# Token-tile loop and work buffers of the MoE overflow path

A Trainium2 kernel in Tile, reviewed for correctness before it was run.

## The reference

~~~python
import jax, jax.numpy as jnp
from jax import lax
import numpy as np
D_MODEL = 1024
BATCH = 1
SEQ = 256
DEPTH = 2
CHUNK = 64
N_MIXERS = 2
N_GLA_LAYERS = (DEPTH + 1) // 2
N_LRU_LAYERS = DEPTH // 2
EPS = 1e-6
GLA_HEADS = 4
GLA_DK = D_MODEL // 2 // GLA_HEADS
GLA_DV = D_MODEL // GLA_HEADS
GLA_QK = GLA_HEADS * GLA_DK
GLA_VD = GLA_HEADS * GLA_DV
GLA_GATE_RANK = 16
GLA_GATE_TAU = 16.0
GLA_IN = 2 * GLA_QK + 2 * GLA_VD + GLA_GATE_RANK
LRU_WIDTH = D_MODEL
LRU_BLOCKS = 4
LRU_BLOCK_W = LRU_WIDTH // LRU_BLOCKS
CONV_W = 4
LRU_C = 8.0
N_EXPERTS = 16
N_GROUPS = 4
EXPERTS_PER_GROUP = N_EXPERTS // N_GROUPS
TOP_K = 2
D_EXPERT = 512
kernel_name = "hybrid_gla_rglru_grouped_moe_adaln"
def rmsnorm(x, g):
    x32 = x.astype(jnp.float32)
    inv = lax.rsqrt(jnp.mean(x32 * x32, axis=-1, keepdims=True) + EPS)
    return (x32 * inv).astype(x.dtype) * g
def modulate(h, shift, scale):
    return h * (1 + scale[:, None]) + shift[:, None]
def gla_mixer(h, w_in, w_gate_up, b_gate, norm_g, w_out):
    B, S, _ = h.shape
    N = S // CHUNK
    proj = h @ w_in
    q, k, v, g, a_lr = jnp.split(
        proj, [GLA_QK, 2 * GLA_QK, 2 * GLA_QK + GLA_VD, 2 * GLA_QK + 2 * GLA_VD], axis=-1)
    log_a = jax.nn.log_sigmoid((a_lr @ w_gate_up + b_gate).astype(jnp.float32)) / GLA_GATE_TAU
    def chunked(t, d):
        return t.reshape(B, N, CHUNK, GLA_HEADS, d)
    q = chunked(q, GLA_DK) * (GLA_DK ** -0.5)
    k = chunked(k, GLA_DK)
    v = chunked(v, GLA_DV)
    cum = jnp.cumsum(chunked(log_a, GLA_DK), axis=2)
    total = cum[:, :, -1]
    k_dec = k * jnp.exp(total[:, :, None] - cum).astype(k.dtype)
    gamma = jnp.exp(total).astype(h.dtype)
    def step(s_prev, xs):
        qn, kn, vn, gn = xs
        inter = jnp.einsum('bchk,bhkv->bchv', qn * gn[:, None], s_prev)
        scores = jnp.einsum('bchk,bshk->bhcs', qn, kn)
        intra = jnp.einsum('bhcs,bshv->bchv', scores, vn)
        s_new = gn[..., None] * s_prev + jnp.einsum('bshk,bshv->bhkv', kn, vn)
        return s_new, inter + intra
    s0 = jnp.zeros((B, GLA_HEADS, GLA_DK, GLA_DV), h.dtype)
    xs = (jnp.moveaxis(q, 1, 0), jnp.moveaxis(k_dec, 1, 0),
          jnp.moveaxis(v, 1, 0), jnp.moveaxis(gamma, 1, 0))
    _, o = lax.scan(step, s0, xs)
    o = jnp.moveaxis(o, 0, 1).reshape(B, S, GLA_HEADS, GLA_DV)
    o = rmsnorm(o, norm_g) * jax.nn.silu(g).reshape(B, S, GLA_HEADS, GLA_DV)
    return o.reshape(B, S, GLA_VD) @ w_out
def lru_mixer(h, w_in, conv_w, conv_b, w_r, b_r, w_i, b_i, lam, w_out):
    B, S, _ = h.shape
    proj = h @ w_in
    gate_br, xb = jnp.split(proj, 2, axis=-1)
    xp = jnp.pad(xb, ((0, 0), (CONV_W - 1, 0), (0, 0)))
    xc = conv_b + sum(xp[:, j:j + S] * conv_w[j] for j in range(CONV_W))
    xg = xc.reshape(B, S, LRU_BLOCKS, LRU_BLOCK_W)
    r = jax.nn.sigmoid(jnp.einsum('bshi,hij->bshj', xg, w_r) + b_r).reshape(B, S, LRU_WIDTH)
    i = jax.nn.sigmoid(jnp.einsum('bshi,hij->bshj', xg, w_i) + b_i).reshape(B, S, LRU_WIDTH)
    log_a = (-LRU_C * r.astype(jnp.float32)) * jax.nn.softplus(-lam.astype(jnp.float32))
    a = jnp.exp(log_a)
    mult = jnp.sqrt(-jnp.expm1(2.0 * log_a))
    b = (xc * i).astype(jnp.float32) * mult
    def combine(left, right):
        a1, b1 = left
        a2, b2 = right
        return a1 * a2, a2 * b1 + b2
    _, hs = lax.associative_scan(combine, (a, b), axis=1)
    y = hs.astype(h.dtype) * jax.nn.gelu(gate_br)
    return y @ w_out
def grouped_moe(h, router_w, router_bias, w_gate, w_up, w_down):
    B, S, D = h.shape
    t = h.reshape(-1, D)
    scores = jax.nn.sigmoid((t @ router_w).astype(jnp.float32))
    sel = scores + router_bias.astype(jnp.float32)
    grouped = sel.reshape(-1, N_GROUPS, EXPERTS_PER_GROUP)
    group_score = lax.top_k(grouped, TOP_K)[0].sum(-1)
    grp = jnp.argmax(group_score, axis=-1)
    in_group = jnp.take_along_axis(grouped, grp[:, None, None], axis=1)[:, 0]
    _, local = lax.top_k(in_group, TOP_K)
    expert_idx = grp[:, None] * EXPERTS_PER_GROUP + local
    w = jnp.take_along_axis(scores, expert_idx, axis=1)
    w = w / jnp.sum(w, axis=-1, keepdims=True)
    combine = jnp.sum(jax.nn.one_hot(expert_idx, N_EXPERTS, dtype=jnp.float32) * w[..., None], axis=1)
    combine = combine.astype(t.dtype)
    out = jnp.zeros_like(t)
    for e in range(N_EXPERTS):
        he = jax.nn.silu(t @ w_gate[e]) * (t @ w_up[e])
        out = out + combine[:, e:e + 1] * (he @ w_down[e])
    return out.reshape(B, S, D)
def setup_inputs(seed: int = 0) -> dict:
    key = jax.random.key(seed)
    ks = iter(jax.random.split(key, 40))
    f32 = jnp.float32
    def nrm(shape, scale):
        return jax.random.normal(next(ks), shape, f32) * scale
    def gain(shape):
        return 1.0 + nrm(shape, 0.05)
    D = D_MODEL
    p = {}
    p["x"] = nrm((BATCH, SEQ, D), 1.0)
    p["c"] = nrm((BATCH, D), 1.0)
    p["gla_w_in"] = nrm((N_GLA_LAYERS, D, GLA_IN), D ** -0.5)
    p["gla_w_gate_up"] = nrm((N_GLA_LAYERS, GLA_GATE_RANK, GLA_QK), GLA_GATE_RANK ** -0.5)
    p["gla_b_gate"] = nrm((N_GLA_LAYERS, GLA_QK), 0.1)
    p["gla_norm_g"] = gain((N_GLA_LAYERS, GLA_DV))
    p["gla_w_out"] = nrm((N_GLA_LAYERS, GLA_VD, D), GLA_VD ** -0.5)
    p["lru_w_in"] = nrm((N_LRU_LAYERS, D, 2 * LRU_WIDTH), D ** -0.5)
    p["lru_conv_w"] = nrm((N_LRU_LAYERS, CONV_W, LRU_WIDTH), CONV_W ** -0.5)
    p["lru_conv_b"] = nrm((N_LRU_LAYERS, LRU_WIDTH), 0.02)
    p["lru_w_r"] = nrm((N_LRU_LAYERS, LRU_BLOCKS, LRU_BLOCK_W, LRU_BLOCK_W), LRU_BLOCK_W ** -0.5)
    p["lru_b_r"] = nrm((N_LRU_LAYERS, LRU_BLOCKS, LRU_BLOCK_W), 0.02)
    p["lru_w_i"] = nrm((N_LRU_LAYERS, LRU_BLOCKS, LRU_BLOCK_W, LRU_BLOCK_W), LRU_BLOCK_W ** -0.5)
    p["lru_b_i"] = nrm((N_LRU_LAYERS, LRU_BLOCKS, LRU_BLOCK_W), 0.02)
    u = jax.random.uniform(next(ks), (N_LRU_LAYERS, LRU_WIDTH), f32, 0.9, 0.999)
    a_base = u ** (1.0 / LRU_C)
    p["lru_lambda"] = jnp.log(a_base) - jnp.log1p(-a_base)
    p["lru_w_out"] = nrm((N_LRU_LAYERS, LRU_WIDTH, D), LRU_WIDTH ** -0.5)
    p["router_w"] = nrm((D, N_EXPERTS), D ** -0.5)
    p["router_bias"] = nrm((N_EXPERTS,), 0.01)
    p["moe_w_gate"] = nrm((DEPTH, N_EXPERTS, D, D_EXPERT), D ** -0.5)
    p["moe_w_up"] = nrm((DEPTH, N_EXPERTS, D, D_EXPERT), D ** -0.5)
    p["moe_w_down"] = nrm((DEPTH, N_EXPERTS, D_EXPERT, D), D_EXPERT ** -0.5)
    p["norm_mix_g"] = gain((DEPTH, D))
    p["norm_ffn_g"] = gain((DEPTH, D))
    p["ada_w"] = nrm((DEPTH, D, 6 * D), 0.5 * D ** -0.5)
    p["ada_b"] = nrm((DEPTH, 6 * D), 0.02)
    p["final_norm_g"] = gain((D,))
    return p
def reference(x, c, gla_w_in, gla_w_gate_up, gla_b_gate, gla_norm_g, gla_w_out,
              lru_w_in, lru_conv_w, lru_conv_b, lru_w_r, lru_b_r, lru_w_i, lru_b_i,
              lru_lambda, lru_w_out, router_w, router_bias, moe_w_gate, moe_w_up,
              moe_w_down, norm_mix_g, norm_ffn_g, ada_w, ada_b, final_norm_g):
    cond = jax.nn.silu(c)
    for i in range(DEPTH):
        sh1, sc1, g1, sh2, sc2, g2 = jnp.split(cond @ ada_w[i] + ada_b[i], 6, axis=-1)
        h = modulate(rmsnorm(x, norm_mix_g[i]), sh1, sc1)
        j = i // N_MIXERS
        if i % N_MIXERS == 0:
            mix = gla_mixer(h, gla_w_in[j], gla_w_gate_up[j], gla_b_gate[j],
                            gla_norm_g[j], gla_w_out[j])
        else:
            mix = lru_mixer(h, lru_w_in[j], lru_conv_w[j], lru_conv_b[j], lru_w_r[j],
                            lru_b_r[j], lru_w_i[j], lru_b_i[j], lru_lambda[j], lru_w_out[j])
        x = x + g1[:, None] * mix
        h = modulate(rmsnorm(x, norm_ffn_g[i]), sh2, sc2)
        x = x + g2[:, None] * grouped_moe(h, router_w, router_bias,
                                          moe_w_gate[i], moe_w_up[i], moe_w_down[i])
    return rmsnorm(x, final_norm_g)
_drawn_inputs = setup_inputs
def setup_inputs(seed=0):
    import zlib
    import numpy as np
    out = dict(_drawn_inputs(seed))
    spreads = {}
    factors = {'lru_conv_b': 2.69, 'lru_b_r': 64.0, 'lru_b_i': 8.0}
    for name, (base, spread) in spreads.items():
        noise = np.random.default_rng([zlib.crc32(name.encode()), seed]).standard_normal(out[name].shape)
        drawn = base * np.exp(spread * noise) if base else spread * noise
        out[name] = __import__('jax').numpy.asarray(drawn.astype(out[name].dtype))
    for name, factor in factors.items():
        out[name] = (out[name] * factor).astype(out[name].dtype)
    return out
~~~

## The kernel before

This version passed the check below.

Parts that the change does not touch are left out, as marked.

~~~python
from contextlib import ExitStack
import concourse.bass as bass
import concourse.tile as tile
from concourse import mybir
from concourse.bass import ds
F32 = mybir.dt.float32
I32 = mybir.dt.int32
AF = mybir.ActivationFunctionType
OP = mybir.AluOpType
AX = mybir.AxisListType
PSUM = bass.MemoryType.PSUM
P = 128
D = 1024
S = 256
NM = S // P
DE = 512
NE = 16
NG = 4
EPS = 1e-6
BIG = 1e30
FAR = 4096.0
UNITS = [
# ... lines 23 to 30 left out
NS = 2
ND = NE - NS
SLOTS = 18
HALVES = [slice(0, 512), slice(512, 1024)]
TAIL = [(slice(0, 512), 0), (slice(512, 768), 0), (slice(768, 1024), 1024)]
FILL = 400
class Stream:
# ... lines 38 to 44 left out
    def ahead(self, n):
        while len(self.tiles) < min(n, len(self.fns)):
            if not getattr(self.fns[len(self.tiles)], "known", lambda: True)():
                break
            t = self.pool.tile([P, 2048], F32, name="w")
# ... lines 50 to 59 left out
def trunk(ctx, tc, I, out):
    nc = tc.nc
    V, A, G, T = nc.vector, nc.scalar, nc.gpsimd, nc.tensor
    cst = ctx.enter_context(tc.tile_pool(name="cst", bufs=1))
    ring = ctx.enter_context(tc.tile_pool(name="ring", bufs=SLOTS))
    wk = ctx.enter_context(tc.tile_pool(name="wk", bufs=1))
    sm = ctx.enter_context(tc.tile_pool(name="sm", bufs=2))
    pp = ctx.enter_context(tc.tile_pool(name="pp", bufs=8, space=PSUM))
    stream = Stream(ring, SLOTS - 5)
    def bank():
        return pp.tile([P, 512], F32, name="ps")
    def big(name):
        return ring.tile([P, 2048], F32, name="w")
    def mid(name):
        return wk.tile([P, 1024], F32, name="mid", tag="mid", bufs=3)
    def s2(name):
        return sm.tile([P, 512], F32, name="s2", tag="s2", bufs=5)
    x = cst.tile([P, NM, D], F32, name="x")
    cond = cst.tile([P, 8], F32, name="cond")
# ... lines 79 to 81 left out
    tab = cst.tile([P, 512], F32, name="tab")
    V.memset(tab, 0.0)
    ADA_B, NORM, FINAL, GLA_G = 0, 24, 32, 34
# ... lines 85 to 90 left out
    ident = cst.tile([P, P], F32, name="ident")
    one = cst.tile([P, 1], F32, name="one")
    ones = one.to_broadcast([P, P])
    after = s2("after")[:, 0:P]
    strict = cst.tile([P, P], F32, name="strict")
    chunk3 = cst.tile([P, 3], F32, name="chunk")
    chunk, e16 = chunk3[:, 0:2], chunk3[:, 2:3]
    iot2 = cst.tile([P, 2 * P], F32, name="iot")
    iot = iot2[:, 0:P]
    pid = cst.tile([P, 1], F32, name="pid")
# ... lines 101 to 110 left out
    half = cst.tile([P, 16], F32, name="half")
    V.memset(half, -0.5)
    putab = cst.tile([P, 8], F32, name="putab")
    G.iota(putab, pattern=[[P, 8]], base=0, channel_multiplier=1, allow_small_or_imprecise_dtypes=True)
    utab = cst.tile([P, 4], F32, name="utab")
    G.iota(utab, pattern=[[2 * P, 4]], base=P, channel_multiplier=0, allow_small_or_imprecise_dtypes=True)
    desc = cst.tile([P, 16], F32, name="desc")
    V.tensor_scalar(desc, iot[:, 0:16], -1.0, 16.0, op0=OP.mult, op1=OP.add)
    low = cst.tile([P, 4, 4], F32, name="low")
# ... lines 120 to 122 left out
    rtab = cst.tile([P, 3, ND], F32, name="rtab")
    bc = cst.tile([P, 2, NE], F32, name="bc")
    be, ce = bc[:, 0], bc[:, 1]
    bc0 = cst.tile([P, 2, NE], F32, name="bc0")
# ... lines 127 to 138 left out
    rw = cst.tile([P, 8, NE], F32, name="rw")
    G.dma_start(rw.rearrange("p (h j) e -> p h (j e)", j=4), I["router_w"].rearrange("(h p j) e -> p h (j e)", p=P, j=4))
    rows = cst.tile([1, NE], F32, name="rows")
# ... lines 142 to 147 left out
    G.dma_start(cvr[56:64], I["lru_lambda"][0].rearrange("(c p) -> c p", p=P))
    low_rank = mid("alr")
    alr, wa, gtab = low_rank[:, 0:S], low_rank[:, S:2 * S].rearrange("p (j e) -> p j e", e=32), low_rank[:, 512:1024]
    V.memset(low_rank[:, S:1024], 0.0)
# ... lines 152 to 156 left out
    rb = cst.tile([P, NE], F32, name="rb")
# ... lines 158 to 239 left out
    tabT = cst.tile([P, 4, 64], F32, name="tabT")
# ... lines 241 to 244 left out
    ngT = cst.tile([P, 2], F32, name="ngT")
# ... lines 246 to 250 left out
    def fill(n=1):
        for _ in range(min(n, len(jobs))):
# ... lines 253 to 255 left out
            acc = dst[:, hf * 512:(hf + 1) * 512] if wide else sm.tile([P, 512], F32, name="acc", bufs=2)
# ... lines 257 to 270 left out
    def fill_now(acc=None):
        l, which, hf, dst, gain = jobs.pop(0)
        r = ADA_B + l * 12 + which * 2 + hf
        if acc is None:
            acc = sm.tile([P, 512], F32, name="acc", bufs=2)
# ... lines 276 to 301 left out
    def scale_shift(l, i, by_half=False):
        g = cst.tile([P, 8], F32, name=f"gs{l}{i}")
        s = cst.tile([P, 8], F32, name=f"sh{l}{i}")
# ... lines 305 to 308 left out
    def gate_vec(l, i):
        g = wk.tile([P, D], F32, name="gate", bufs=2)
# ... lines 311 to 314 left out
    def rsqrt(ss):
        r = sm.tile([P, 1], F32, name="rstd")
# ... lines 317 to 326 left out
    def rsqrt2(ss):
        r = sm.tile([P, NM], F32, name="rstd2", bufs=1)
# ... lines 329 to 332 left out
    def stats(m):
        ss = sm.tile([P, 2], F32, name="ss")
# ... lines 335 to 337 left out
    def new_h():
        return wk.tile([P, NM, D], F32, name="h"), big("hT").rearrange("p (k t) -> p k t", k=8)
# ... lines 340 to 380 left out
    def out_route(l, yT, gate, gs, rest=None, last=None):
# ... lines 382 to 384 left out
        R = route_begin()
# ... lines 386 to 402 left out
        with tc.manual_schedule(engines={T.engine}):
# ... lines 404 to 417 left out
            if late:
                accs = mid("acc")
                fill_now(accs[:, 0:512])
            else:
# ... lines 422 to 448 left out
    def gla(gs):
# ... lines 450 to 453 left out
        v = big("v").rearrange("p (m n) -> p m n", m=2)
        la = mid("la").rearrange("p (m n) -> p m n", m=2)
        ed = mid("ed").rearrange("p (m n) -> p m n", m=2)
        def bend(b):
            settle()
# ... lines 459 to 509 left out
        gam = sm.tile([P, 16], F32, name="gam", bufs=1)
        A.activation(gam, psg[:, 0:16], AF.Exp, scale=1.0 / 16.0)
        kd = h[:, :, 0:512]
        for m in range(NM):
            V.tensor_mul(kd[:, m], pst[2][m], ed[:, m])
        qT = mid("qT").rearrange("p (h t) -> p h t", h=4)
        w = get2()
        for hd in range(4):
# ... lines 518 to 549 left out
        def o_part(m):
            pso = [bank(), bank()]
            ss = sm.tile([P, 4], F32, name="ss4")
# ... lines 553 to 600 left out
    def lru_consts():
        cv = cst.tile([P, 64], F32, name="cv")
# ... lines 603 to 606 left out
        e = sm.tile([P, 8], F32, name="lc_e", bufs=1)
        s = sm.tile([P, 8], F32, name="lc_s", bufs=1)
        q = sm.tile([P, 8], F32, name="lc_q", bufs=1)
        t = sm.tile([P, 8], F32, name="lc_t", bufs=1)
# ... lines 611 to 623 left out
        sp = cst.tile([P, 2, 8], F32, name="sp")
# ... lines 625 to 686 left out
    def rt(name, *shape):
        return sm.tile([P, *shape], F32, name="r_" + name, bufs=1)
# ... lines 689 to 695 left out
    def router_shift(R, s, at):
        ps = R["ps"][:, 3 * NE:4 * NE]
        if at == 0:
            R["b"] = sm.tile([1, NE], F32, name="r_b", bufs=1)
# ... lines 700 to 725 left out
        V.tensor_add(pr[:, :, 4:6], s4[:, :, 0:4:2], s4[:, :, 1:4:2])
        sk, sj = (s4[:, :, :, None].to_broadcast([P, NG, 4, 4]), s4[:, :, None, :].to_broadcast([P, NG, 4, 4]))
        V.tensor_tensor(gt, sj, sk, op=OP.is_gt)
        V.tensor_reduce(gs, pr, axis=AX.X, op=OP.max)
        V.tensor_tensor(eq, sj, sk, op=OP.is_equal)
        V.tensor_reduce(mx, gs, axis=AX.X, op=OP.max)
        V.tensor_tensor(eq, eq, low[:, None].to_broadcast([P, NG, 4, 4]), op=OP.mult)
        V.scalar_tensor_tensor(goh, gs, mx, desc[:, 16 - NG:16], op0=OP.is_equal, op1=OP.mult)
        V.tensor_add(gt, gt, eq)
        V.tensor_reduce(mx, goh, axis=AX.X, op=OP.max)
        V.tensor_reduce(rank, gt, axis=AX.X, op=OP.add)
        V.tensor_scalar(goh, goh, mx, None, op0=OP.is_equal)
        gb = goh[:, :, None].to_broadcast([P, NG, 4])
        for dst, n, op in ((ohs, 2.0, OP.is_lt), (oh[:, 0], 0.0, OP.is_equal), (oh[:, 1], 1.0, OP.is_equal)):
            V.scalar_tensor_tensor(dst.rearrange("p (g k) -> p g k", k=4), rank, n, gb, op0=op, op1=OP.mult)
    def route_count(R, m):
        ps = R["ps"]
        if m == 0:
            for q, t in enumerate((strict, ones, ones)):
                T.matmul(ps[:, q * NE:(q + 1) * NE], t, R["ohs"][:, 0], start=q == 0, stop=q == 0, skip_group_check=True)
        else:
            for q, t in ((1, strict), (2, ones)):
                T.matmul(ps[:, q * NE:(q + 1) * NE], t, R["ohs"][:, 1], start=False, stop=True, skip_group_check=True)
    def slots(R, tab, name, ms, first=False):
        n = len(ms)
        m0 = ms[0]
        pos = R["ps"][:, m0 * NE:(m0 + n) * NE].rearrange("p (m e) -> p m e", m=n)
        ov, sl = rt("ov" + name, n, NE), rt("sl2", NM, NE)[:, 0:n]
        pw, sv, su = rt("pw2", NM, 2, NE)[:, 0:n], rt("sv" + name, n * 2), rt("su" + name, n * 2, 4)
        V.tensor_tensor(ov, pos, tab[:, 1, None, :].to_broadcast([P, n, NE]), op=OP.is_ge)
        V.tensor_tensor(sl, pos, tab[:, 0, None, :].to_broadcast([P, n, NE]), op=OP.add)
        V.scalar_tensor_tensor(sl, ov, FAR, sl, op0=OP.mult, op1=OP.add)
        V.tensor_tensor(pw, R["oh"][:, m0:m0 + n], sl[:, :, None, :].to_broadcast([P, n, 2, NE]), op=OP.mult)
        V.tensor_reduce(sv, pw.rearrange("p m c e -> p (m c) e"), axis=AX.X, op=OP.add)
        if first:
            return ov, sv, sv[:, :, None]
        V.tensor_tensor(su, sv[:, :, None].to_broadcast([P, 2 * n, 4]), utab[:, None, :].to_broadcast([P, 2 * n, 4]),
                        op=OP.subtract)
        return ov, sv, su
    def one_hot(su, w, n=2 * P):
        oh = sm.tile([P, 2 * P], F32, name="onehot", bufs=2)[:, 0:n]
        V.tensor_scalar(oh, iot2[:, 0:n], su[:, 0, w:w + 1], None, op0=OP.is_equal)
        V.scalar_tensor_tensor(oh, iot2[:, 0:n], su[:, 1, w:w + 1], oh, op0=OP.is_equal, op1=OP.add)
        return oh
    def gather(h, m, oh, ps, b, js=range(4)):
        hv = h[:, m, :].rearrange("t (b j p) -> t b j p", b=2, j=4)
        for j in js:
            T.matmul(ps[j // 2][:, j % 2 * 2 * P:(j % 2 + 1) * 2 * P], hv[:, b, j, :], oh, start=m == 0 and j % 2 == 0,
                     stop=m == 1 and j % 2 == 1, skip_group_check=True)
    def gather_copy(ps, xg, b, gs):
        for j in range(4):
            bent(xg[:, 4 * b + j], ps[j // 2][:, j % 2 * 2 * P:(j % 2 + 1) * 2 * P], 4 * b + j, gs)
    def gather_begin(R):
        xg = big("xg").rearrange("p (k t) -> p k t", k=8)
        R["gps"] = [bank(), bank()]
        su = slots(R, bc0, "0", [0], True)[2]
        with tc.issue_after(mark["x"]):
            return xg, one_hot(su, 0, P)
    def gather_tile(R, h, oh, m, b, js=range(4)):
        hv = h[:, m, :].rearrange("t (b j p) -> t b j p", b=2, j=4)
        for j in js:
            T.matmul(R["gps"][b][:, j * P:(j + 1) * P], hv[:, b, j, :], oh, start=m == 0 and j == 0,
                     stop=m == 1 and j == 3, skip_group_check=True)
    def gather_end(l, R, h, xg, gs):
        oh = one_hot(slots(R, bc0, "1", [1], True)[2], 0, P)
        R["order"] = route_order(l, R)
        stream.ahead(stream.at + SLOTS - 1)
        for b in range(2):
            gather_tile(R, h, oh, 1, b)
            for j in range(4):
                bent(xg[:, 4 * b + j, 0:P], R["gps"][b][:, j * P:(j + 1) * P], 4 * b + j, gs)
    def route_order(l, R):
        cnt = R["ps"][:, 2 * NE:3 * NE]
        key, rank = rt("key", ND), rt("rank", ND)
        tmp = s2("order")
        cmp, prod = [tmp[:, i * 256:i * 256 + ND * ND].rearrange("p (e r) -> p e r", e=ND) for i in range(2)]
        V.scalar_tensor_tensor(key, cnt[:, NS:], 16.0, desc[:, NS:], op0=OP.mult, op1=OP.add)
        V.tensor_tensor(cmp, key[:, None, :].to_broadcast([P, ND, ND]), key[:, :, None].to_broadcast([P, ND, ND]),
                        op=OP.is_gt)
        V.tensor_reduce(rank, cmp, axis=AX.X, op=OP.add)
        V.tensor_tensor(cmp, rank[:, :, None].to_broadcast([P, ND, ND]),
                        iot[:, None, 0:ND].to_broadcast([P, ND, ND]), op=OP.is_equal)
        ordf = rt("ordf", ND)
        V.tensor_mul(prod, cmp.rearrange("p e r -> p r e"), rtab[:, 2, None, :].to_broadcast([P, ND, ND]))
        V.tensor_reduce(ordf, prod, axis=AX.X, op=OP.add)
        ordi = sm.tile([1, ND], I32, name="r_ordi")
        V.tensor_copy(ordi, ordf[0:1])
        order[l] = ordi
        return cnt, cmp, prod
    def route_end(R, cnt, cmp, prod):
        for i, dst in ((0, be), (1, ce)):
            V.tensor_mul(prod, cmp, rtab[:, i, None, :].to_broadcast([P, ND, ND]))
            V.tensor_reduce(dst[:, NS:], prod, axis=AX.X, op=OP.add)
        ov, sv, su = slots(R, bc, "", [0, 1])
        pw, den, wv = rt("pw2", NM, 2, NE), rt("den", NM), R["wv"]
        V.tensor_tensor(pw, R["oh"], R["sc"][:, :, None, :].to_broadcast([P, NM, 2, NE]), op=OP.mult)
        V.tensor_reduce(wv.rearrange("p m c -> p (m c)"), pw.rearrange("p m c e -> p (m c) e"), axis=AX.X, op=OP.add)
        V.tensor_add(den, wv[:, :, 0], wv[:, :, 1])
        V.reciprocal(den, den)
        V.tensor_mul(wv, wv, den[:, :, None].to_broadcast([P, NM, 2]))
        ovf, fl = rt("ovf", NE), rt("fl", 1)
        V.tensor_tensor(ovf, cnt, ce, op=OP.is_gt)
        V.tensor_reduce(fl, ovf, axis=AX.X, op=OP.max)
        fli = sm.tile([1, 1], I32, name="r_fli")
        V.tensor_copy(fli, fl[0:1, 0:1])
        dg = mid("dg").rearrange("p (q t) -> p q t", q=8)
        for q in range(8):
            c, m = (q // 2) % 2, q % 2
            src = sv[:, 2 * m + c:2 * m + c + 1] if q < 4 else wv[:, m, c:c + 1]
            V.tensor_scalar(dg[:, q], ident, src, None, op0=OP.mult)
        R.update(ov=ov, su=su, dg=dg, flag=fli)
    def spread(R):
        sr = mid("sr")
        for q in range(2):
            ps = bank()
            T.matmul(ps, ones, R["dg"][:, 4 * q:4 * q + 4].rearrange("p q t -> p (q t)"), start=True, stop=True)
            A.copy(sr[:, q * 512:(q + 1) * 512], ps)
        R["sr"] = sr.rearrange("p (q t) -> p q t", q=4)
    def moe(l, h, hT, R, gs, g2, done=None):
        def prepare(w, su):
            xg = big("xg").rearrange("p (k t) -> p k t", k=8)
            oh = [one_hot(su[:, 2 * m:2 * m + 2], w) for m in range(NM)]
            for b in range(2):
                ps = [bank(), bank()]
                for m in range(NM):
                    gather(h, m, oh[m], ps, b)
                gather_copy(ps, xg, b, gs)
            return xg
        def weigh(u):
            sr = R["sr"]
            wt = s2("wt").rearrange("p (c t) -> p c t", c=2)
            for c in range(2):
                V.scalar_tensor_tensor(wt[:, c], sr[:, c], putab[:, u:u + 1], sr[:, 2 + c], op0=OP.is_equal, op1=OP.mult)
            V.tensor_add(wt[:, 0], wt[:, 0], wt[:, 1])
            return wt[:, 0]
        def groups(unit):
            w = min(n for _, _, n in unit)
            w = {1: 1, 2: 2, 4: 4}[w]
            res, at = [], 0
            for i, (_, _, n) in enumerate(unit):
                for q in range(0, n, w):
                    res.append((i, (at + q) * 32, w * 32))
                at += n
            return res
        def up_proj(unit, xg, t0):
            ps = bank()
            for s in range(2):
                w = [stream.get("u").rearrange("p (j n) -> p j n", j=4) for _ in unit]
                for j in range(4):
                    k = 4 * s + j
                    for i, p0, n in groups(unit):
                        T.matmul(ps[p0:p0 + n], xg[:, k, t0 + p0:t0 + p0 + n], w[i][:, j, :], start=k == 0, stop=k == 7)
            return ps
        def down_proj(unit, aT):
            ps = [bank(), bank()]
            for s in range(2):
                w = [stream.get("u").rearrange("p (j n) -> p j n", j=2) for _ in unit]
                for j in range(2):
                    k = 2 * s + j
                    for hf in range(2):
                        for i, p0, n in groups(unit):
                            T.matmul(ps[hf][p0:p0 + n], aT[:, k, p0:p0 + n], w[i][:, j, hf * 512:(hf + 1) * 512],
                                     start=k == 0, stop=k == 3)
            return ps
        def down_part(unit, aT, w, q):
            sl, at = TAIL[q]
            c = sl.stop - sl.start
            ps = bank()
            for k in range(4):
                for i, p0, n in groups(unit):
                    T.matmul(ps[p0:p0 + n, 0:c], aT[:, k, p0:p0 + n], w[i][:, at + k * c:at + (k + 1) * c],
                             start=k == 0, stop=k == 3)
            return ps[:, 0:c]
        def scatter(y, wt, parts=HALVES):
            for sl in parts:
                for m in range(NM):
                    ps = bank()[:, 0:sl.stop - sl.start]
                    T.matmul(ps, wt[:, m * P:(m + 1) * P], y[:, sl], start=True, stop=True)
                    V.tensor_add(x[:, m, sl], x[:, m, sl], ps)
        def overflow():
            with tc.issue_after(mark["load"]):
                flag = nc.values_load(R["flag"][0:1, 0:1], min_val=0, max_val=1)
            with tc.If(flag > 0):
                co = sm.tile([P, NM, NE], F32, name="o_co", bufs=1)
                c2 = sm.tile([P, NM, NE], F32, name="o_c2", bufs=1)
                for m in range(NM):
                    V.tensor_scalar(co[:, m], R["oh"][:, m, 0], R["wv"][:, m, 0:1], None, op0=OP.mult)
                    V.scalar_tensor_tensor(c2[:, m], R["oh"][:, m, 1], R["wv"][:, m, 1:2], co[:, m],
                                           op0=OP.mult, op1=OP.add)
                V.tensor_mul(co, c2, R["ov"])
                with tc.For_i(0, NE, 1) as e:
                    def load(name, b, j, js, sl):
                        t = sm.tile([P, 512], F32, name="acc", bufs=2)
                        n = P * js
                        nc.sync.dma_start(t, I[name][l][ds(e, 1), b * n:(b + 1) * n, sl]
                                          .rearrange("o (p j) n -> (o p) j n", j=js)[:, j, :])
                        return t
                    bent_before = mark["bent"]
                    cc = sm.tile([P, NM], F32, name="o_cc", bufs=1)
                    V.tensor_copy(cc[:, :, None], co[:, :, ds(e, 1)])
                    for m in range(1):
                        tT, am = mid("o_hT").rearrange("p (k t) -> p k t", k=8), mid("o_act")
                        hv = h[:, m, :].rearrange("t (b j p) -> t b j p", b=2, j=4)
                        for b in range(2):
                            ps = bank()
                            for j in range(4):
                                T.transpose(ps[:, j * P:(j + 1) * P], hv[:, b, j, :], ident)
                            for j in range(4):
                                bent(tT[:, 4 * b + j], ps[:, j * P:(j + 1) * P], 4 * b + j, gs)
                        pgu = []
                        for name in ("moe_w_gate", "moe_w_up"):
                            pm = bank()
                            for k in range(8):
                                T.matmul(pm, tT[:, k], load(name, k // 4, k % 4, 4, slice(0, 512)), start=k == 0, stop=k == 7)
                            pgu.append(pm)
                        act, aT = am[:, 0:DE], am[:, DE:].rearrange("p (k t) -> p k t", k=4)
                        A.activation(act, pgu[0], AF.Silu)
                        V.tensor_mul(act, act, pgu[1])
                        ps = bank()
                        av = act.rearrange("t (b p j) -> t b j p", b=2, j=2)
                        for k in range(4):
                            T.transpose(ps[:, k * P:(k + 1) * P], av[:, k // 2, k % 2, :], ident)
                        A.copy(aT, ps.rearrange("p (k t) -> p k t", k=4))
                        for sl in HALVES:
                            py = bank()
                            for k in range(4):
                                T.matmul(py, aT[:, k], load("moe_w_down", k // 2, k % 2, 2, sl), start=k == 0, stop=k == 3)
                            V.scalar_tensor_tensor(act, py, cc[:, m:m + 1], g2[:, sl], op0=OP.mult, op1=OP.mult)
                            V.tensor_add(x[:, m, sl], x[:, m, sl], act)
                    mark["bent"] = bent_before
        xg = R["xg"]
        stream.look = SLOTS - 2
        with tc.issue_after(mark["bent"]):
            route_end(R, *R["order"])
        pend = None
        for u, unit in enumerate(UNITS):
            t0 = (u - 1) % 2 * P if u else 0
            if u == len(UNITS) - 2:
                scatter(*pend)
                pend = None
                overflow()
            if u + 1 == len(UNITS):
                stream.look = SLOTS - 3
            y = mid("y")
            pg = up_proj(unit, xg, t0)
            if u:
                settle()
            pu = up_proj(unit, xg, t0)
            if u == 0:
                spread(R)
                settle()
            act = s2("act")
            A.activation(act, pg, AF.Silu)
            V.tensor_mul(act, act, pu)
            if pend:
                scatter(*pend, HALVES[0:1])
            if u % 2 == 0 and u + 1 < len(UNITS):
                xg = prepare(u // 2, R["su"])
            wt = weigh(u)
            ps = bank()
            last = u + 1 == len(UNITS)
            j = 4 if last else 2
            av = act.rearrange("t (b p j) -> t b j p", j=j, p=P)
            for k in range(4):
                T.transpose(ps[:, k * P:(k + 1) * P], av[:, k // j, k % j, :], ident)
            aT = s2("aT").rearrange("p (k t) -> p k t", k=4)
            A.copy(aT, ps.rearrange("p (k t) -> p k t", k=4))
            if pend:
                scatter(*pend, HALVES[1:2])
            if last:
                for q, (sl, _) in enumerate(TAIL):
                    if q < 2:
                        w = [stream.get("u") for _ in unit]
                        py = down_part(unit, aT, w, q)
                    V.tensor_mul(y[:, sl], py, g2[:, sl])
                    if q == 1:
                        py = down_part(unit, aT, w, 2)
                    scatter(y, wt, [sl])
                    if done:
                        done(q)
                return
            py = down_proj(unit, aT)
            with tc.issue_after(mark["bent"]):
                for hf in range(2):
                    sl = slice(hf * 512, (hf + 1) * 512)
                    V.tensor_mul(y[:, sl], py[hf], g2[:, sl])
            pend = (y, wt)
    gs = scale_shift(0, 0, by_half=True)
    g1 = gate_vec(0, 0)
    gf = scale_shift(0, 1)
    g2 = gate_vec(0, 1)
    gn = scale_shift(1, 0)
    k0 = []
    oT, rest = gla(gs)
    h, hT, R = out_route(0, oT, g1, gf, rest)
    ss0 = sm.tile([P, 3, NM], F32, name="ss3", bufs=1)
    moe(0, h, hT, R, gf, g2, done=lambda q: last_squares(q, ss0))
    stream.look = SLOTS - 5
    h, hT = norm(rsqrt2(ss0), gn)
    g1 = gate_vec(1, 0)
    gf = scale_shift(1, 1)
    g2 = gate_vec(1, 1)
    yT = lru(h, hT, *k0)
    fg = []
    def final_gain():
        fg.append(wk.tile([P, D], F32, name="gate", bufs=2))
        for hf in range(2):
            ps = bank()
            T.matmul(ps, ident[:, FINAL + hf:FINAL + hf + 1].to_broadcast([P, P]), tab, start=True, stop=True)
            A.copy(fg[0][:, hf * 512:(hf + 1) * 512], ps)
    h, hT, R = out_route(1, yT, g1, gf, last=final_gain)
    o, ss = (mid("o"), mid("o")), sm.tile([P, 3, NM], F32, name="ss3", bufs=1)
    def done(q):
        last_squares(q, ss)
        for m in range(NM):
            sl = TAIL[q][0]
            V.tensor_mul(o[m][:, sl], x[:, m, sl], fg[0][:, sl])
    moe(1, h, hT, R, gf, g2, done)
    r = rsqrt2(ss)
    with tc.issue_after(mark["rsqrt"]):
        V.tensor_scalar(o[0], o[0], r[0], None, op0=OP.mult)
        V.tensor_scalar(o[1][:, 0:512], o[1][:, 0:512], r[1], None, op0=OP.mult)
    A.activation(o[1][:, 512:D], o[1][:, 512:D], AF.Copy, scale=r[1])
    for m in range(NM):
        (nc.sync, A)[m].dma_start(out[0, m * P:(m + 1) * P, :], o[m])
_INS = ["x", "c", "gla_w_in", "gla_w_gate_up", "gla_b_gate", "gla_norm_g", "gla_w_out", "lru_w_in", "lru_conv_w",
        "lru_conv_b", "lru_w_r", "lru_b_r", "lru_w_i", "lru_b_i", "lru_lambda", "lru_w_out", "router_w",
        "router_bias", "moe_w_gate", "moe_w_up", "moe_w_down", "norm_mix_g", "norm_ffn_g", "ada_w", "ada_b",
        "final_norm_g"]
def kernel(**inputs):
    import numpy as np
    import concourse.bacc as bacc
    from concourse.bass_utils import run_bass_kernel_spmd
    nc = bacc.Bacc("TRN2", target_bir_lowering=False, num_devices=1)
    arrays, aps = {}, {}
    for name in _INS:
        a = np.ascontiguousarray(inputs[name])
        arrays[f"in_{name}_dram"] = a
        aps[name] = nc.dram_tensor(f"in_{name}_dram", a.shape, mybir.dt.from_np(a.dtype), kind="ExternalInput").ap()
    out = nc.dram_tensor("out_0_dram", (1, S, D), F32, kind="ExternalOutput").ap()
    with tile.TileContext(nc) as tc, ExitStack() as ctx:
        trunk(ctx, tc, aps, out)
    r = run_bass_kernel_spmd(nc, [arrays], core_ids=[0])
    return r.results[0]["out_0_dram"]
~~~

## The change

The overflow branch recomputes experts densely for tokens that found no slot in the packed units. The change makes it cover both 128-token tiles (`range(NM)`) rather than only the first. The transposed-input buffer `tT` and the activation buffer `am` are taken once per expert iteration and shared by both tiles. The branch's demand on the three `mid` slots therefore stays at two.

~~~diff
--- before.py
+++ after.py
@@ -922,10 +922,10 @@
                         return t
                     bent_before = mark["bent"]
                     cc = sm.tile([P, NM], F32, name="o_cc", bufs=1)
                     V.tensor_copy(cc[:, :, None], co[:, :, ds(e, 1)])
-                    for m in range(1):
-                        tT, am = mid("o_hT").rearrange("p (k t) -> p k t", k=8), mid("o_act")
+                    tT, am = mid("o_hT").rearrange("p (k t) -> p k t", k=8), mid("o_act")
+                    for m in range(NM):
                         hv = h[:, m, :].rearrange("t (b j p) -> t b j p", b=2, j=4)
                         for b in range(2):
                             ps = bank()
                             for j in range(4):
~~~

## The check

The check is the build for the chip, then a run in the instruction-level simulator with its race detector on. The run must end, and the outputs must be finite and agree with the reference within bounds. The ways it can end:

A. it passes
B. a data race: two accesses to the same memory (SBUF, PSUM or DRAM) that nothing orders, a PSUM bank conflict among them
C. a semaphore race: a wait that different increments can meet, or an increment or clear that is not ordered with a wait and can change what the wait sees
D. deadlock or hang: instructions wait on each other for ever, whether the build finds the cycle, the simulator stops, or the run times out
E. NaN or inf turns up in an output or on the way
F. wrong values: finite, but they differ from the reference by more than the check allows
G. a read of memory that was never written or still holds another tile's data, or an access out of bounds
H. the build refuses the kernel: no space, an operand or instruction that the hardware rules do not allow, or a check of the builder such as low-precision accumulation
I. the chip stops the program with an error

## The review, before the run

**Slots of tag `mid` (bufs=3).** At `overflow()` the previous unit's `y` has just been consumed by `scatter(*pend)`, and `dg` was consumed by `spread`. `R["sr"]` is still live because `weigh` reads it for the last two units. The branch takes two tiles, `o_hT` and `o_act`, so 1 + 2 = 3. The old one-trip loop had the same count, and the hoist keeps it for two trips. In layer 1, the two `o` tiles are created before `moe` but first written in `done`, after this branch, so they hold no slot here.

**Reuse of `tT` between tiles.** Trip m=1 writes `tT` through `bent` while trip m=0's gate and up matmuls may still be reading it as the stationary operand. Both are accesses to one Tile tile, so the write-after-read edge is recorded. Each trip writes all 8 x 128 columns before its matmuls read them.

**Reuse of `am`.** In each trip `act` passes through Silu, the multiply by `pgu[1]`, the transposes, and then serves as scratch for `py * cc * g2`. The last reader in m=0 is `V.tensor_add(x[:, m, sl], x[:, m, sl], act)`. The first writer in m=1 is `A.activation(act, pgu[0], AF.Silu)`. That edge crosses engines and Tile tracks it. `aT` is rewritten by `A.copy` only after m=0's eight down matmuls, by the same tracking. The two halves of `am` are disjoint and each is written before it is read.

**PSUM.** One trip takes 2 + 2 + 1 + 2 = 7 banks. Two trips take 14 against `bufs=8`, so banks are now recycled inside the loop body, which did not happen before. Each bank has a finite consumer: `bent`, Silu or the multiply, `A.copy`, or the `scalar_tensor_tensor`. First writes follow code order, so no m=0 bank waits on an m=1 bank. Accumulating groups open with `start=k == 0`, which clears the whole bank's written bits, as the Trainium skill's PSUM page describes. Stale bits in a recycled bank are therefore harmless.

**Weight loads.** `load` runs 8 + 8 + 8 = 24 times per tile, so 48 times per expert, through two `acc` slots. The 24 loads already recycled those slots, and each tile has a single matmul reader. The offsets repeat the same 24 forms of `ds(e, 1)`, so no new indexing form appears. Whatever `acc` tiles are live outside the branch are unchanged.

**Indices for m=1.** `h[:, 1, :]`, `cc[:, 1:2]` and `x[:, 1, sl]` are all inside NM=2. `co` and `cc` were already computed for both tiles. `h` is still live because the branch itself reads it through `hv`.

**Marks.** `bent_before` is saved before the m loop and restored after it. Later `tc.issue_after(mark["bent"])` calls therefore do not point into the loop.

**Numerics.** `ov` marks positions at or beyond capacity, and `slots` moves those to `FAR`, so packed units skip them. Adding them back for both tiles is the right sum. Positions in tile 1 follow those of tile 0, so overflow falls mostly in tile 1, which the old trip count skipped. Since that version passed, the check's inputs probably never raise the flag, or their tile-1 overflow stays within the bounds. Either way this version's values are no worse.

**Semaphores.** All are generated by Tile. The loop and `If` were already there, and only the body is longer.

**Least trust.** The new recycling of PSUM banks inside the `If`/`For_i` body, together with two trips over one `tT`/`am` pair, is the only structure not exercised before. It closes because consumers precede reuse in code order and no tile needed by m=0 is first written after one of m=1. The body of `bent` is not shown. It is already called eight times in a trip, so further calls add no new kind of dependency.

Chances: A 0.90, B 0.015, C 0.01, D 0.035, E 0.005, F 0.015, G 0.005, H 0.01, I 0.005.

Forecast: A.

## The result

The version passed the check. It also gave the right result on a Trainium2 chip.

## An earlier try

An earlier version of this change deadlocked:

~~~text
DeadlockException: Deadlock detected!
Tile mid_2159 (needed by I-2137, BassTileConditionalBlock from kernel.py::908) is waiting for a slot of tag 'mid' (without tag= or offset=, a tile's tag is its name) of pool 'wk' (bufs=3); only 1 of that tag's slots is held (by mid_1306), but this control-flow block can't start until as many are free as its body uses.
If the tiles on a line above must be live at the same time, raise bufs= for their tag or give some of them another tag.
  line 1066, in kernel: with tile.TileContext(nc) as tc, ExitStack() as ctx:
~~~

From that version to this one:

~~~diff
--- before.py
+++ after.py
@@ -917,27 +917,27 @@
                     def load(name, b, j, js, sl):
                         t = sm.tile([P, 512], F32, name="acc", bufs=2)
                         n = P * js
                         nc.sync.dma_start(t, I[name][l][ds(e, 1), b * n:(b + 1) * n, sl]
                                           .rearrange("o (p j) n -> (o p) j n", j=js)[:, j, :])
                         return t
                     bent_before = mark["bent"]
                     cc = sm.tile([P, NM], F32, name="o_cc", bufs=1)
                     V.tensor_copy(cc[:, :, None], co[:, :, ds(e, 1)])
+                    tT, am = mid("o_hT").rearrange("p (k t) -> p k t", k=8), mid("o_act")
                     for m in range(NM):
-                        tT, am = mid("o_hT").rearrange("p (k t) -> p k t", k=8), mid("o_act")
                         hv = h[:, m, :].rearrange("t (b j p) -> t b j p", b=2, j=4)
                         for b in range(2):
                             ps = bank()
                             for j in range(4):
                                 T.transpose(ps[:, j * P:(j + 1) * P], hv[:, b, j, :], ident)
                             for j in range(4):
-                                V.tensor_copy(tT[:, 4 * b + j], ps[:, j * P:(j + 1) * P])
+                                bent(tT[:, 4 * b + j], ps[:, j * P:(j + 1) * P], 4 * b + j, gs)
                         pgu = []
                         for name in ("moe_w_gate", "moe_w_up"):
                             pm = bank()
                             for k in range(8):
                                 T.matmul(pm, tT[:, k], load(name, k // 4, k % 4, 4, slice(0, 512)), start=k == 0, stop=k == 7)
                             pgu.append(pm)
                         act, aT = am[:, 0:DE], am[:, DE:].rearrange("p (k t) -> p k t", k=4)
                         A.activation(act, pgu[0], AF.Silu)
                         V.tensor_mul(act, act, pgu[1])
~~~

## Why

The riskiest place is the `mid` tag, and the earlier try decides it. That try took `o_hT` and `o_act` inside `for m in range(NM)`, four tiles in the body, with `bufs=3`. The build refused it: "only 1 of that tag's slots is held (by mid_1306), but this control-flow block can't start until as many are free as its body uses". The waiter is the conditional block itself, and two free slots were not enough.

In code order, the holder comes first. By reading, it is `sr`: `spread(R)` writes it in unit 0, and `weigh(u)` still reads it in the last two units, after `overflow()`. The other candidates are finished before the block. `dg` is last read by `spread`, and the previous `y` is consumed by `scatter(*pend)` just above `overflow()`. The message does not say which buffer mid_1306 is, nor which layer failed. If it is `sr`, the block waits for a slot that is released only by reads placed behind the block.

The passing version moves the one line `tT, am = mid("o_hT")...` above the loop. The body then has two tiles of the tag. One held plus two needed is three, exactly `bufs=3`. The earlier try also copied with `V.tensor_copy` instead of `bent`, but that does not change how many `mid` tiles the printed body takes.

No slack is left. Calling `overflow()` before `scatter(*pend)` would leave `y` held, and two plus two exceeds three (not run).

The same entry rule bears on `ps`. The body calls `bank()` 14 times against `bufs=8`, and it built, so the demand cannot be the plain number of calls. A demand capped at `bufs` fits both builds: three for `mid` in the earlier try, and eight of eight banks here, up from seven. The exact rule is not shown. The shown code holds no bank across the block: `route_end` has read `R["ps"]`, `gather_end` has read `R["gps"]`, and `scatter` has consumed its own banks.

Sharing `tT` and `am` brings write-after-read between trips. The m=1 `bent` writes follow m=0's gate and up matmuls. The m=1 `A.activation(act, pgu[0], AF.Silu)` follows m=0's last `V.tensor_add(x[:, m, sl], x[:, m, sl], act)`. These are accesses to the same tiles, so the framework records the dependencies. Each trip rewrites what it reads, and each accumulating PSUM group opens with `start=k == 0`.

For the numbers, `bent` with `gs` matches how `gather_copy` builds `xg`. A plain `V.tensor_copy`, as in the earlier try, would by that comparison feed the experts input without scale and shift (not run, since the build stopped first). `cc[:, m:m + 1]`, `h[:, m, :]` and `x[:, m, sl]` stay inside NM=2.

The evidence does not settle whether the branch ran. The version with `range(1)` passed too. So either the flag was never raised, or the missing tile-1 contribution stayed within the bounds. If the flag was never raised, the pass shows that the body builds and schedules, not that its values or orderings were exercised.

## On a chip

The check counts a PSUM bank conflict as a data race, and on the chip, the Trainium skill's PSUM page says, such a collision raises an error and mostly corrupts reads. The chip run gave the right result. Nothing shown says that the flag was raised there, so the two-tile branch itself may be untried on silicon.

## The review in hindsight

The forecast was right, and the deciding step was the count "so 1 + 2 = 3" together with "the hoist keeps it for two trips". The error text of the earlier try confirms both halves: one slot held outside, and a body that must not ask for more than the other two.

There is a real gap in the PSUM step. It closed the recycling with "no m=0 bank waits on an m=1 bank", which looks only at order inside the body. The message shows that a control-flow block also needs its slots free before it starts, so the banks held across `overflow()` had to be counted as well. The shown reads of the earlier banks, among them those in `scatter(*pend)`, `gather_end` and `route_end(R, *R["order"])`, close that count as far as the code is printed, but the review did not use them for it.

It also gave the least trust to bank recycling and to the shared `tT`/`am` pair. The earlier try stopped at `mid`, where held and needed slots now fill all three.

Its remark that the inputs "probably never raise the flag, or their tile-1 overflow stays within the bounds" was a proper limit on what a pass would show.

## What to carry to other kernels

When a statically unrolled loop inside a conditional block gains trips, count the tiles of each tag over the whole body and add those held across the block. The build can refuse the block even when trips could reuse slots one after another. A body that takes more tiles of a tag than `bufs` can still build, as `ps` did here, where by reading no slot of the tag is held across the block. Taking a buffer once above the loop keeps that count independent of the trips. When a branch depends on the data, a pass vouches for its values only if the branch was taken.
